# A change to a kernel

A Trainium2 kernel in Tile. Each change is traced through the code before it is run; then its result is given, and at the end why.

## The inputs

From the reference program:

~~~python
D_MODEL = 1024
BATCH = 1
SEQ = 2048
DEPTH = 1
CHUNK = 64
D_MIX = D_MODEL
D_SSM = D_MIX // 2
D_ATT = D_MIX - D_SSM
SSM_GROUP = 16
N_SSM_GROUPS = D_SSM // SSM_GROUP
SSM_STATE = 64
HEAD_DIM = 64
N_HEADS = D_ATT // HEAD_DIM
LEFT_CHUNKS = 8
BAND = (LEFT_CHUNKS + 1) * CHUNK
MAX_REL = 128
D_FF = -(-8 * D_MODEL // (3 * 256)) * 256
D_IN = D_SSM + 3 * D_ATT
EPS = 1e-6
DT_MIN = 1e-3
DT_MAX = 1e-1
kernel_name = "hymba_s5_chunked_attention_block"
_drawn_inputs = setup_inputs
def setup_inputs(seed: int = 0) -> dict:
    key = jax.random.key(seed)
    ks = jax.random.split(key, 24)
    f32 = jnp.float32
    L, G, P, H = DEPTH, N_SSM_GROUPS, SSM_STATE, SSM_GROUP
    def nrm(k, shape, scale):
        return jax.random.normal(k, shape, f32) * scale
    def gain(k, n):
        return 1.0 + 0.05 * jax.random.normal(k, (L, n), f32)
    lam_re = -0.5 + 0.01 * jax.random.normal(ks[3], (L, G, P), f32)
    lam_im = math.pi * jnp.arange(P, dtype=f32)[None, None, :] + 0.01 * jax.random.normal(ks[4], (L, G, P), f32)
    log_dt = jax.random.uniform(ks[5], (L, G), f32, math.log(DT_MIN), math.log(DT_MAX))
    return {
        "x": jax.random.normal(ks[0], (BATCH, SEQ, D_MODEL), f32),
        "norm_mix_g": gain(ks[1], D_MODEL),
        "w_in": nrm(ks[2], (L, D_MODEL, D_IN), D_MODEL ** -0.5),
        "ssm_lam_re": lam_re,
        "ssm_lam_im": lam_im,
        "ssm_log_dt": log_dt,
        "ssm_b_re": nrm(ks[6], (L, G, P, H), (2.0 * H) ** -0.5),
        "ssm_b_im": nrm(ks[7], (L, G, P, H), (2.0 * H) ** -0.5),
        "ssm_c_re": nrm(ks[8], (L, G, H, P), (2.0 * P) ** -0.5),
        "ssm_c_im": nrm(ks[9], (L, G, H, P), (2.0 * P) ** -0.5),
        "ssm_d": nrm(ks[10], (L, G, H), 1.0),
        "ssm_w_glu": nrm(ks[11], (L, D_SSM, D_SSM), D_SSM ** -0.5),
        "ssm_b_glu": nrm(ks[12], (L, D_SSM), 0.02),
        "attn_rel_bias": nrm(ks[13], (L, N_HEADS, 2 * MAX_REL + 1), 0.5),
        "norm_ssm_out_g": gain(ks[14], D_SSM),
        "norm_att_out_g": gain(ks[15], D_ATT),
        "w_out": nrm(ks[16], (L, D_MIX, D_MODEL), D_MIX ** -0.5),
        "norm_ffn_g": gain(ks[17], D_MODEL),
        "w_gate": nrm(ks[18], (L, D_MODEL, D_FF), D_MODEL ** -0.5),
        "w_up": nrm(ks[19], (L, D_MODEL, D_FF), D_MODEL ** -0.5),
        "w_down": nrm(ks[20], (L, D_FF, D_MODEL), D_FF ** -0.5),
        "norm_final_g": 1.0 + 0.05 * jax.random.normal(ks[21], (D_MODEL,), f32),
    }
def setup_inputs(seed=0):
    import zlib
    import numpy as np
    out = dict(_drawn_inputs(seed))
    spreads = {}
    factors = {'ssm_lam_re': 200.0,
     'ssm_b_glu': 8.0,
     'ssm_lam_im': 35.184,
     'ssm_log_dt': 40.232,
     'ssm_b_re': 49.168,
     'ssm_b_im': 49.328,
     'ssm_c_re': 49.432,
     'ssm_c_im': 49.312}
    for name, (base, spread) in spreads.items():
        noise = np.random.default_rng([zlib.crc32(name.encode()), seed]).standard_normal(out[name].shape)
        drawn = base * np.exp(spread * noise) if base else spread * noise
        out[name] = __import__('jax').numpy.asarray(drawn.astype(out[name].dtype))
    for name, factor in factors.items():
        out[name] = (out[name] * factor).astype(out[name].dtype)
    return out
~~~

## The kernel

This version passes the check below. Parts that the changes do not touch are left out, as marked.

~~~python
import math
from contextlib import ExitStack
from itertools import chain, cycle, islice
import concourse.bass as bass
import concourse.tile as tile
from concourse import mybir
from concourse.masks import make_identity
F32 = mybir.dt.float32
F32R = mybir.dt.float32r
I32 = mybir.dt.int32
AF = mybir.ActivationFunctionType
ALU = mybir.AluOpType
AX = mybir.AxisListType
P = 128
SEQ, D = 2048, 1024
KT = D // P
DS = 512
NG, CH, NS = 32, 16, 64
NPR = NG // 2
L = 8
NC = SEQ // L
GB, GP = 4, 2
H, HD = 8, 64
SB = 512
NSB = SEQ // SB
# ... lines 26 to 30 left out
NSMALL = 100
# ... lines 32 to 48 left out
CUT = -8, -2, 2, 7, 13, 19, 24
CUTL = -8, -2, 2, 7, 13, 19, 23
ORDER = "sptf"
PINA = True
YL = 8
YX = 9
X1B = 6
TAIL = (0, 512), (512, 256), (768, 256)
MAGIC = 12582912.0
F2 = NF // 2
SB_, CB_, GB_ = 5, 5, 10
# ... lines 60 to 66 stand in the diff
class Ordered:
    def __init__(self, tc):
        self.tc = tc
    def matmul(self, *a, **b):
        return self.tc.keep_in_program_order(self.tc.nc.tensor.matmul(*a, **b))
    def transpose(self, *a, **b):
        return self.tc.keep_in_program_order(self.tc.nc.tensor.transpose(*a, **b))
class K:
    def __init__(self, tc, io):
        self.tc, self.nc, self.io = tc, tc.nc, io
        self.n = 0
        self.te = Ordered(tc)
        self.ta = self.te if PINA else tc.nc.tensor
    def t(self, pool, tag, shape, dt=F32, **kw):
        self.n += 1
        return pool.tile(list(shape), dt, tag=tag, name=f"{tag}_{self.n}", **kw)
def f32(ap):
    return ap.bitcast(F32)
def newton(k, pool, ps, n, w):
    V = k.nc.vector
    v, f, y, o = (k.t(pool, t, [P, w], bufs=2) for t in ("nv", "nf", "ny", "no"))
    V.tensor_scalar(v[:], ps, 1.0 / n, EPS, op0=ALU.mult, op1=ALU.add)
    V.tensor_copy(f[:], v[:].bitcast(I32))
    V.tensor_scalar(f[:], f[:], -0.5, 1597463007.0, op0=ALU.mult, op1=ALU.add)
    V.tensor_copy(y[:].bitcast(I32), f[:])
    V.tensor_scalar(v[:], v[:], -0.5, None, op0=ALU.mult)
    for a, b in ((y, o), (o, y), (y, o)):
        V.tensor_tensor(f[:], a[:], a[:], op=ALU.mult)
        V.tensor_tensor(f[:], f[:], v[:], op=ALU.mult)
        V.scalar_tensor_tensor(b[:], f[:], 1.5, a[:], op0=ALU.add, op1=ALU.mult)
    return o
def tok_sums(k, te, ps, c, sq):
    for i in range(4):
        te.matmul(ps[:, c + i : c + i + 1], sq[:, i * P : (i + 1) * P], k.ones[:], start=True, stop=True)
def spread(k, te, pb, o, c):
    for i in range(4):
        te.matmul(pb[:, i * P : (i + 1) * P], o[:, c + i : c + i + 1].to_broadcast([P, P]), k.ident[:], start=True, stop=True)
def rstd_steps(k, te, psum, pool, tag, sq, n, out, **kw):
    nt = out.shape[-1] // P
    ps = k.t(psum, *tag, **kw)
    sqs = sq if isinstance(sq, list) else [sq]
    for i in range(nt):
        for m, sq in enumerate(sqs):
            te.matmul(ps[:, i : i + 1], sq[:, i * P : (i + 1) * P], k.ones[:], start=m == 0, stop=m == len(sqs) - 1)
    with k.tc.high_priority():
        o = newton(k, pool, ps[:, :nt], n, nt)
    yield
    pb = k.t(psum, *tag, **kw)
    for i in range(nt):
        te.matmul(pb[:, i * P : (i + 1) * P], o[:, i : i + 1].to_broadcast([P, P]), k.ident[:], start=True, stop=True)
    k.nc.scalar.copy(out, pb[:, : nt * P])
    yield
def mm3(te, out, whi, wlo, xhi, xlo, first, last, **kw):
    te.matmul(out, whi, xhi, start=first, stop=False, **kw)
    te.matmul(out, whi, xlo, start=False, stop=False, **kw)
    te.matmul(out, wlo, xhi, start=False, stop=last, **kw)
def split(k, hi, lo, raw, lo_eng=None):
    nc = k.nc
    return nc.scalar.copy(hi, raw), (lo_eng or nc.gpsimd).tensor_tensor(lo, raw, f32(hi), op=ALU.subtract)
def ssm_prologue(k, ident, S):
    tc, nc, io = k.tc, k.nc, k.io
    V = nc.vector
    with tc.tile_pool(name="pro", bufs=1) as p:
        lr, li, ld = (k.t(p, n, [P, NPR]) for n in ("lr", "li", "ld"))
        nc.gpsimd.dma_start(lr[:], io["lam_re"])
        nc.gpsimd.dma_start(li[:], io["lam_im"])
# ... lines 133 to 139 left out
        ddt = k.t(p, "ddt", [CH, NG])
# ... lines 141 to 143 left out
        small = k.t(p, "small", [P, NSMALL, NPR])
# ... lines 145 to 223 left out
        def cmul(our, oui, xr, xi, yr, yi, shape, neg=False, eng=V, tag="cm"):
# ... lines 225 to 227 left out
            def v(m):
                a = k.t(p, tag + m, [P, w])[:, :n]
                if len(shape) == 3:
                    return a.rearrange("p (a b c) -> p a b c", a=shape[0], b=shape[1])
                return a.rearrange("p (a b) -> p a b", a=shape[0])
            for out, op, y1, y2 in ((our, ops[0], yr, yi), (oui, ops[1], yi, yr)):
                t1, t2 = v("1"), v("2")
                ins = eng.tensor_tensor(t1, xr, y1, op=ALU.mult)
                if n > 256:
                    k.tc.keep_in_program_order(ins)
# ... lines 238 to 244 stand in the diff
                    k.te.transpose(ps[:, c, :], wt[c][:, q].rearrange("p j c -> p (j c)"), ident[:])
                nc.scalar.copy(bst[:, 2 * q : 2 * q + 2].rearrange("p g c n -> p c g n"), ps[:, :2].rearrange("p c (g n) -> p c g n", g=2))
                if q % 2:
                    yield
            nc.gpsimd.dma_start(S["bst"][b_], bst.rearrange("p g c n -> p (g c n)"))
        bbr, bbi = k.t(p, "bbr", [P, NPR, CH]), k.t(p, "bbi", [P, NPR, CH])
        def bc(a, n):
            return a.unsqueeze(2).to_broadcast([P, NPR, n])
        cmul(bbr[:], bbi[:], bc(fr[:], CH), bc(fi[:], CH), br[:], bi[:], [NPR, CH])
        pr, pi = k.t(p, "pr", [P, NPR, 9]), k.t(p, "pi", [P, NPR, 9])
        V.memset(pr[:, :, 0:1], 1.0)
        V.memset(pi[:, :, 0:1], 0.0)
        V.tensor_copy(pr[:, :, 1:2], ar[:].unsqueeze(2))
        V.tensor_copy(pi[:, :, 1:2], ai[:].unsqueeze(2))
        def extend(tr, ti, base, n, **kw):
            def b(a):
                return a[:, :, base : base + 1].to_broadcast([P, NPR, n])
            o = 1 if tr.shape[2] == 9 else 0
            cmul(tr[:, :, base + 1 : base + 1 + n], ti[:, :, base + 1 : base + 1 + n],
                 tr[:, :, o : o + n], ti[:, :, o : o + n], b(tr), b(ti), [NPR, n], **kw)
        extend(pr, pi, 1, 1)
        extend(pr, pi, 2, 2)
        extend(pr, pi, 4, 4)
        def pc(a, qs, n):
            return a[:, qs, :n].unsqueeze(3).to_broadcast([P, 4, n, CH])
        def rc(a, qs):
# ... lines 271 to 282 stand in the diff
            cmul(vt[0], vt[1], pc(pr, qs, 9), pc(pi, qs, 9), cc(cr, qs, 9), cc(ci, qs, 9), [4, 9, CH], neg=True)
            for g2 in range(2):
# ... lines 285 to 296 stand in the diff
        k.tc.keep_in_program_order(G.tensor_copy(a8[:, 0, :, 0:1], pr[:, :, 8:9]))
        G.tensor_copy(a8[:, 1, :, 0:1], pi[:, :, 8:9])
        for b_ in (0, 1, 3):
            extend(a8[:, 0], a8[:, 1], b_, b_ + 1, **kw)
        G.tensor_copy(a8[:, :, :, 8:9], a8[:, :, :, 7:8])
        for b_ in (0, 1, 3):
            extend(a8[:, 0, :, 8:], a8[:, 1, :, 8:], b_, b_ + 1, **kw)
# ... lines 304 to 336 stand in the diff
    tc, nc, io = k.tc, k.nc, k.io
    with ExitStack() as cx:
# ... lines 339 to 344 stand in the diff
        wh, wl = k.t(p1, "wuh", [P, KT, DS], F32R), k.t(p1, "wul", [P, KT, DS], F32R)
        te = k.te
        X, ST, pbs = {}, {}, {}
        def halves(t):
            return [t[:, :SB], t[:, SB:]]
        def operands(b):
            if b % 2 == 0:
                ts = [k.t(aw, f"{n}{q}", [P, SB], F32R)[:] for q in range(KT) for n in ("hi", "lo")]
            else:
                ts = []
                for _ in range(2):
                    ts += halves(k.t(aw, "raw", [P, 1024], F32R, bufs=2)[:])
                w = k.t(aw, "w", [P, 2, 1024], F32R, bufs=WB)
                ts += halves(w[:, 0]) + halves(w[:, 1])
                ts += [k.t(aw, "xt", [P, SB], F32R, bufs=XB)[:] for _ in range(2)]
                ts += [k.t(aw, f"{n}{q}x", [P, SB], F32R)[:] for q in range(DB) for n in ("hi", "lo")]
            return list(zip(ts[::2], ts[1::2]))
        def prep(b, each=None):
            X[b] = operands(b)
            for q in range(KT):
                if each:
                    if q % 2 == 0:
                        xn = next(xns)
                    raw = xn[:, q % 2 * DS : q % 2 * DS + DS]
                    nc.sync.dma_start(raw, io["w_u"][q * P : (q + 1) * P, :])
                    nc.scalar.copy(wh[:, q, :], raw)
                    nc.vector.tensor_tensor(wl[:, q, :], raw, f32(wh[:, q, :]), op=ALU.subtract)
                xt = k.t(p3, "xt", [P, SB])
                nc.sync.dma_start(xt[:], io["xp"][q * P : (q + 1) * P, b * SB : (b + 1) * SB])
# ... lines 374 to 392 stand in the diff
            return a.rearrange("p (j c) -> p j c", j=L)
        def spread_(b):
            ps = k.t(psum2, "pp", [P, SB])
            spread(k, te, ps, ST[b], 0)
            rsn = S["rsn"][:, b * SB : (b + 1) * SB]
            if b == 0:
                nc.scalar.copy(rsn, ps[:])
                pbs[b] = cj(rsn)
            else:
                pb = k.t(p1, "pb", [P, SB])
                nc.scalar.copy(pb[:], ps[:])
                nc.scalar.copy(cj(rsn), jc(pb[:]))
                pbs[b] = jc(pb[:])
        def evac(b, f, ps):
            us = k.t(p3, "us", [P, L, NC // NSB])
            nc.vector.tensor_tensor(us[:], (jc if b else cj)(ps[:]), pbs[b], op=ALU.mult)
            nc.gpsimd.dma_start(S["u"][f * P : (f + 1) * P, b], us[:])
        def group(b, f, pf=False):
            ps = k.t(k.pfs, "pf", [P, SB]) if pf else k.t(psum, "ps", [P, SB])
            for q in range(KT):
                mm(b, f, ps, q)
            return ps
        def finish(b, pss):
            with tc.high_priority():
                spread_(b)
                for f in range(4):
                    evac(b, f, pss[f])
        def long(n):
            for _ in range(n):
                next(pro)
        pro = ssm_prologue(k, ident, S)
        next(pro)
        held = [k.t(psum, "ps", [P, SB]) for _ in range(4)]
        def first(q):
            for f in range(4):
                mm(BLOCKS[0], f, held[f], q)
        xs = [k.t(aw, "w", [P, 2, 1024], bufs=WB) for _ in range(2)]
        xns = cycle([x[:, m] for x in xs for m in range(2)])
        prep(BLOCKS[0], first)
        with tc.high_priority(offset=-LATER):
            next(pro)
        sums(BLOCKS[0])
        for n in range(1, NSB):
# ... lines 436 to 462 stand in the diff
    U = k.t(p, "U", [P, GB, NC])
    def load(out, in_):
        ins = nc.sync.dma_start(out, in_)
        if b == 0:
            k.tc.keep_in_program_order(ins)
    for j in range(L):
        load(U[j * CH : (j + 1) * CH].rearrange("c g (n t) -> c g n t", n=NSB), S["u"].rearrange("(c g) n j t -> c g n j t", c=CH)[:, GB * b : GB * b + GB, :, j])
    gs = slice(GB * b, GB * b + GB)
    bst = k.t(p, "Bst", [P, GB, P])
    load(bst[:].rearrange("p g m -> p (g m)"), S["bst"][b // 2][:, (b % 2) * GB * P : (b % 2 + 1) * GB * P])
    tm = k.t(p, "Tm", [P, GB, P])
    for i in range(L):
        load(tm[i * CH : (i + 1) * CH], S["kt"].rearrange("c g a m -> c g (a m)")[:, gs, P - CH * i : 2 * P - CH * i])
    vm = k.t(p, "Vm", [P, GB, P])
    load(vm[:], S["v"].rearrange("q g c n m -> (c n) (q g) m")[:, gs, CH:])
    for _ in range(YL):
        yield
    X = k.t(p, "X", [P, 2, GP, NC])
    for q in range(GP):
        ps = k.t(psum, "pj", [P, 2, NC], bufs=2)
        for g2 in range(2):
            k.ta.matmul(ps[:, g2, :], bst[:, 2 * q + g2, :], U[:, 2 * q + g2, :], start=True, stop=True)
        for g2 in range(2):
            for c in range(2):
                nc.scalar.copy(X[g2 * NS : (g2 + 1) * NS, c, q, :], ps[c * NS : (c + 1) * NS, g2, :])
        yield
    a8 = S["a8"]
    qs = slice(GP * b, GP * b + GP)
    Xk = X[:].rearrange("p r q (k s) -> p r q k s", s=8)
    Xe = Xk[:, :, :, :, 7].rearrange("p r q (a b) -> p r q a b", b=8)
    def step(dst, src, e, n):
        ar = a8[:, 0, qs, (0, 7, 15)[e]].unsqueeze(1).to_broadcast([P, 2, GP]).unsqueeze(3).to_broadcast([P, 2, GP, n])
        aw = S["sw"][:, e, :, qs].unsqueeze(3).to_broadcast([P, 2, GP, n])
        t = k.t(p, "st1", [P, 2, GP, NC // 8])
        t2 = k.t(p, "st2", [P, 2, GP, NC // 8])
        eng.tensor_tensor(t[:, :, :, :n], src, ar, op=ALU.mult)
        eng.tensor_tensor(t2[:, :, :, :n], src[:, ::-1], aw, op=ALU.mult)
        eng.tensor_tensor(dst, dst, t[:, :, :, :n], op=ALU.add)
        eng.tensor_tensor(dst, dst, t2[:, :, :, :n], op=ALU.add)
    def carry(dst, end, i0, n):
        for c in range(2):
            for e in range(2):
                t = k.t(p, "fx", [P, GP, NC // 8, 7])[:, :, :n]
                pw = a8[:, c if e == 0 else 1 - c, qs, i0 : i0 + 7].unsqueeze(2).to_broadcast([P, GP, n, 7])
                eng.tensor_tensor(t, end[:, e].unsqueeze(3).to_broadcast([P, GP, n, 7]), pw, op=ALU.mult)
# ... lines 508 to 512 left out
    for b_ in range(1, 8):
        step(Xe[:, :, :, :, b_], Xe[:, :, :, :, b_ - 1], 1, 4)
# ... lines 515 to 525 left out
    for g2 in range(2):
        for c in range(2):
            eng.dma_start(XGv[c * NS : (c + 1) * NS, :, g2, 1:], X[g2 * NS : (g2 + 1) * NS, c, :, : NC - 1])
    for _ in range(YX):
# ... lines 530 to 532 left out
        ps = k.t(psum, "pj", [P, 2, NC], bufs=2)
        for g2 in range(2):
# ... lines 535 to 559 left out
def att_phase(k, ident, S, aw, x0, roots):
    tc, nc, io, pfs = k.tc, k.nc, k.io, k.pfs
    with ExitStack() as cx:
        hT, vts, qk, keep = {0: tuple(zip(*x0))}, {}, {}, {}
# ... lines 564 to 578 left out
        def hT_unit(sb, q0=0, q1=KT):
# ... lines 580 to 588 left out
            for q in range(q0, q1):
                yield
                load(q + 2)
                xt = xts[q]
# ... lines 593 to 598 left out
        def qk_unit(sb, pr):
# ... lines 600 to 611 left out
            pss = []
            for c in range(2):
                if c == 0 or not both:
                    cc = range(2) if both else (c,)
                    pss += [k.t(pfs, "pf", [P, 512]) for _ in cc]
                    for q in range(KT):
                        cs = slice(q * P, (q + 1) * P)
                        for m in cc:
                            wh, wl = ws[m]
                            mm3(k.ta, pss[m][:], wh[:, cs], wl[:, cs], hi[q], lo[q], q == 0, q == KT - 1)
# ... lines 622 to 625 left out
                ps = pss[c]
                if sb == 0:
                    t = k.t(aa, "yt", [P, SB]) if pr else k.t(aw, "xt", [P, SB], bufs=XB)
                    nc.vector.tensor_tensor(t[:], ps[:], S["rsn"][:, :SB], op=ALU.mult)
                    ps = t
                for hh in range(2):
                    q2h, q2l, k2 = ts[hh]
                    a = slice(hh * 64, hh * 64 + 64)
                    o = slice(64 - hh * 64, 128 - hh * 64)
# ... lines 635 to 639 left out
                    else:
                        nc.scalar.copy(k2[a, -SB:], ps[a, :])
                        nc.vector.tensor_tensor(k2[o, -SB:], ps[a, :], f32(k2[a, -SB:]), op=ALU.subtract)
                        if sb < NSB - 1:
# ... lines 644 to 646 left out
        def v_unit(sb, fh):
            ws = [load_w(sb, 8 + 2 * r + fh) for r in range(2)]
            yield
            for i in range(4):
                vts[4 * sb + i, fh] = k.t(pv, f"v{fh}", [P, H // 2, 2 * HD], F32R)
            hi, lo = hT[sb]
            for i in range(4):
                ps = k.t(pfs, "pf", [P, 256])
                ic = slice(i * P, (i + 1) * P)
                for q in range(KT):
                    cs = slice((q % 4) * 256, (q % 4 + 1) * 256)
# ... lines 658 to 665 left out
                        keep_w(8 + 2 * r + fh)
                vt = vts[4 * sb + i, fh]
                pv3 = ps[:].rearrange("p (h d) -> p h d", h=4)
                if sb == 0:
                    r = roots()[:, i : i + 1]
                    nc.scalar.activation(vt[:, :, :HD], pv3, AF.Copy, scale=r)
                    nc.vector.scalar_tensor_tensor(vt[:, :, HD:], pv3, r, f32(vt[:, :, :HD]), op0=ALU.mult, op1=ALU.subtract)
                else:
                    nc.scalar.copy(vt[:, :, :HD], pv3)
                    nc.vector.tensor_tensor(vt[:, :, HD:], pv3, f32(vt[:, :, :HD]), op=ALU.subtract)
                yield
# ... lines 677 to 687 stand in the diff
            if qp == 0:
                hd = st_head[sb, h] = Head()
                hd.nb = nbs.pop(h) if nbs else load_nb(h)
                hd.s = {}
                hd.p = None
            hd = st_head[sb, h]
            if qp == 2 and (sb, h) < (NSB - 1, H - 1):
                nbs[(h + 1) % H] = load_nb((h + 1) % H)
            q2h, q2l, k2 = qk[sb, pr][hh]
            k0 = max(qp, 4) if sb == 0 else qp
# ... lines 698 to 700 left out
            ps = k.t(psum2, "sc", [P, 2, 512])
            for c in range(nch):
                c0 = k0 * P + c * half + k2.shape[1] - 2 * SB
                cols = slice(c0, c0 + half)
                for n, q2 in ((0, q2h), (1, q2l)):
                    k.ta.matmul(ps[:, c, :half], q2[:, qp * P : (qp + 1) * P], k2[:, cols], start=n == 0, stop=n == 1)
            s = k.t(aa, "s", [P, 640], bufs=3)
            mn = k.t(aa, "mn", [P, 1], bufs=4)
            if (hh, qp) == (0, 0):
                sums[sb, pr] = k.t(aa, "sm", [P, 2, 4], bufs=3)
            nc.vector.tensor_tensor_reduce(
                s[:, :nk].rearrange("p (a b) -> p a b", a=nch), ps[:, :nch, :half],
                hd.nb[:, nk - 1 :: -1].rearrange("p (a b) -> p a b", a=nch), 1.0, 3e38, ALU.add, ALU.min, mn[:])
            nc.scalar.activation(s[:, :nk], s[:, :nk], AF.Exp, bias=mn[:], scale=-1.0, accum_out=sums[sb, pr][:, hh, qp : qp + 1])
            hd.s[qp] = s, k0
        def transp(st):
            sb, pr, hh, qp = st
            hd = st_head[sb, 2 * pr + hh]
            if qp == 0:
                hd.p = k.t(aa, "pth", [P, 5, 4, P], F32R), k.t(aa, "ptl", [P, 5, 4, P], F32R)
# ... lines 721 to 723 left out
            for kb in range(k0, qp + 5):
                k.ta.transpose(pt[:, kb % 5, :], s[:, (kb - k0) * P : (kb - k0 + 1) * P], ident[:])
            runs = [(0, 5)] if sb else ([(4, 5)] if qp == 0 else [(4, 5), (0, qp)])
            for a, b in runs:
                nc.scalar.copy(pth[:, a:b, qp, :], pt[:, a:b, :])
                nc.vector.tensor_tensor(ptl[:, a:b, qp, :], pt[:, a:b, :], f32(pth[:, a:b, qp, :]), op=ALU.subtract)
        def pv_head(st):
            sb, pr, hh, _ = st
            h = 2 * pr + hh
            pth, ptl = st_head[sb, h].p
            if hh == 0:
                yas[sb, pr] = k.t(aa, "ya", [P, SB])
            if hh == 1:
                rs = k.t(aa, "rs", [P, 2, 4], bufs=2)
                nc.vector.reciprocal(rs[:], sums[sb, pr][:])
                rb = rbs[sb, pr] = k.t(aa, "rb", [P, 4, 2, HD])
                nc.scalar.copy(rb[:], rs[:].rearrange("p h i -> p i h").unsqueeze(3).to_broadcast([P, 4, 2, HD]))
# ... lines 741 to 743 left out
            for n, kb in enumerate(kbs):
                a, b = max(0, kb - 4), min(3, kb) + 1
                vt = vts[4 * (sb - 1) + kb, h // 4][:, h % 4, :]
                for m, px in ((0, pth), (1, ptl)):
                    k.ta.matmul(yp[:, a * P : b * P], vt, px[:, kb % 5, a:b, :].rearrange("p a b -> p (a b)"),
                                     start=n == 0 and m == 0, stop=n == len(kbs) - 1 and m == 1)
            yt = k.t(aa, "yt", [P, SB])
            nc.scalar.copy(yt[:64], yp[64:128, :])
            nc.vector.tensor_tensor(ya[hh * 64 : hh * 64 + 64, :], yp[0:64, :], yt[:64], op=ALU.add)
        def pv_scale(st):
            sb, pr, _, _ = st
            ya, rb = yas[sb, pr], rbs.pop((sb, pr))
            pb = k.t(psum, "pj", [P, 512], bufs=2)
            for i in range(4):
                k.ta.matmul(pb[:, i * P : (i + 1) * P], rb[:, i].rearrange("p h d -> p (h d)"), ident[:], start=True, stop=True)
            nc.vector.tensor_tensor(ya[:], ya[:], pb[:], op=ALU.mult)
            nc.sync.dma_start(S["ya"][sb, pr * P : (pr + 1) * P, :], ya[:])
        st_head, yas, sums, rbs = {}, {}, {}, {}
        steps = [(sb, pr, hh, qp) for sb in range(NSB) for pr in range(4) for hh in range(2) for qp in range(4)]
        first = qk_unit(0, 0)
        next(first)
        pro = yield
        pps = k.pro_psum = tc.alloc_tile_pool(name="apro", bufs=6, space=bass.MemoryType.PSUM, reuse_waits="tile")
        next(pro)
        for n, _ in enumerate(first):
            for _ in range(PRO[n]):
                next(pro, None)
        v0 = v_unit(0, 0)
        next(v0)
        for _ in pro:
            pass
# ... lines 775 to 780 stand in the diff
        units = []
        for sb in range(NSB):
            g0 = sb * 32
            C = CUT if sb < NSB - 1 else CUTL
            if sb > 0:
                if DB:
                    units.append(Unit(hT_unit(sb, 0, DB), 2 + DB, g0 + HTA[0], g0 + HTA[1], 2))
                units += [Unit(hT_unit(sb, DB), 2 + KT - DB, g0 + HTS[0], g0 + HTS[1], HTP), Unit(qk_unit(sb, 0), QK_N, g0 + C[0], g0 + C[1], 3, light=LIGHT)]
            units.append(Unit(v_unit(sb, 0), V_N, g0 + C[1], g0 + C[2], 2, light=LIGHT) if sb else Unit(v0, V_N, *V0, done=1))
            units += [ Unit(qk_unit(sb, 1), QK_N, g0 + C[2], g0 + C[3], 2, light=LIGHT),
                      Unit(qk_unit(sb, 2), QK_N, g0 + C[3], g0 + C[4], 2, light=LIGHT), Unit(v_unit(sb, 1), V_N, g0 + C[4], g0 + C[5], 2, light=LIGHT),
                      Unit(qk_unit(sb, 3), QK_N, g0 + C[5], g0 + C[6], 2, light=LIGHT)]
        for b in range(NG // GB):
            units.append(Unit(ssm_unit(k, sp, psum, S, b, k.ssm_eng), SSM_N, 2 + int(SW * b), 2 + int(SW * (b + 1)), light=SL))
        N = len(steps)
        for s in range(N + LAG + 2):
            if s == OPEN:
                aw.release()
                mix = mix_phase(k, S, lambda: k.t(pfs, "pf", [P, 512]))
# ... lines 800 to 817 left out
def mix_phase(k, S, bank):
    tc, nc, io = k.tc, k.nc, k.io
    te = k.te
    with ExitStack() as cx:
        rx = ExitStack()
        my = rx.enter_context(tc.tile_pool(name="my", reuse_waits="tile", bufs=1, side="right"))
        mz = rx.enter_context(tc.tile_pool(name="mz", reuse_waits="tile", bufs=1, side="right"))
        gs, ga, bg = (k.t(mz, n, [P, 4]) for n in ("gs", "ga", "bg"))
        nc.sync.dma_start(gs[:], io["g_ssm"])
        nc.sync.dma_start(ga[:], io["g_att"])
        nc.sync.dma_start(bg[:], io["b_glu"])
        BIG = ("big", [P, 1024])
        W, Wg = {}, {}
        def load_wg():
            for q in range(4):
                wgh, wgl = Wg[q] = k.t(my, f"wgh{q}", [P, DS], F32R), k.t(my, f"wgl{q}", [P, DS], F32R)
                raw = k.t(mz, "sg", [P, DS], bufs=SGB)
                nc.sync.dma_start(raw[:], io["w_glu"][q * P : (q + 1) * P, :])
                split(k, wgh[:], wgl[:], raw[:], nc.vector)
        def load_wo(n, pool, tag, **kw):
            raw = k.t(pool, tag, [P, 1024], **kw)
            nc.sync.dma_start(raw[:], io["w_out"][QS[n] * P : (QS[n] + 1) * P, :])
            return raw
        def split_wo(raws):
            for n, q in enumerate(QS):
                W[q] = k.t(mx, f"woh{q}", [P, D], F32R), k.t(mx, f"wol{q}", [P, D], F32R)
                raw = raws[n] if n < len(raws) else load_wo(n, wr, "xt")
                split(k, W[q][0][:], W[q][1][:], raw[:], nc.vector if n % 2 else nc.gpsimd)
        def squares(src):
            sq = k.t(mz, "sq", [P, SB], bufs=2)
# ... lines 848 to 858 left out
        def load(sb, one=False):
# ... lines 860 to 881 left out
        def glu(b, bank, late=False):
# ... lines 883 to 925 left out
        def w_out(sb, b, i):
# ... lines 927 to 929 left out
            rows = slice(i * P, (i + 2) * P)
            xt = k.t(wr, "xt", [P, 1024], bufs=2)
# ... lines 932 to 966 left out
        mw = rx.enter_context(tc.tile_pool(name="mw", reuse_waits="tile", bufs=2, side="right"))
        wr = rx.enter_context(tc.tile_pool(name="wr", reuse_waits="tile", bufs=2, side="right"))
# ... lines 969 to 971 left out
        for _ in range(PY):
            yield
        for n, _ in enumerate(glu(b, bank, True)):
# ... lines 975 to 982 left out
        for _ in range(PZ):
# ... lines 984 to 988 left out
        for n, _ in enumerate(glu(nxt, bk, True)):
# ... lines 990 to 999 left out
        for sb in range(NSB):
# ... lines 1001 to 1014 left out
            for n in range(4):
# ... lines 1016 to 1028 left out
                if (sb, n) == (NSB - 1, 1):
                    rx.close()
                    k.ga1 = tc.alloc_tile_pool(name="ga1", reuse_waits="tile", bufs=1, side="right")
                    k.gr = tc.alloc_tile_pool(name="gr", reuse_waits="tile", bufs=2, side="right")
                    wr = cx.enter_context(tc.tile_pool(name="wr2", reuse_waits="tile", bufs=2, side="right"))
# ... lines 1034 to 1052 left out
def weight_steps(k, S, tile, tile1):
    nc = k.nc
    V = nc.vector
# ... lines 1056 to 1074 left out
    def second(f):
        a11, _, a12, _, s1 = st.pop(f)
# ... lines 1077 to 1083 left out
def pre_steps(k, S, hf, tile, deep, tile1=None):
    nc = k.nc
    V = nc.vector
# ... lines 1087 to 1104 left out
        V.tensor_tensor(t, b12, b11, op=ALU.subtract)
        put(q, T1, t)
        V.tensor_tensor(b12, b22, b12, op=ALU.subtract)
# ... lines 1108 to 1111 left out
        V.tensor_tensor(b22, b22, t, op=ALU.subtract)
        put(q, T2, b22)
        V.tensor_tensor(b21, b21, b22, op=ALU.subtract)
# ... lines 1115 to 1133 left out
def gate_up_phase(k, S):
    tc, nc, io = k.tc, k.nc, k.io
    V, te = nc.vector, k.te
    with ExitStack() as cx:
        ga = cx.enter_context(tc.tile_pool(name="ga", reuse_waits="tile", bufs=1, side="right"))
        gp = cx.enter_context(tc.tile_pool(name="gp", reuse_waits="tile", bufs=4))
        g2 = cx.enter_context(tc.tile_pool(name="g2", reuse_waits="tile", bufs=2))
        gb = cx.enter_context(tc.tile_pool(name="gb", reuse_waits="tile", bufs=1))
        psum = {n: cx.enter_context(tc.tile_pool(name=f"gps{n}", bufs=b, space=bass.MemoryType.PSUM, reuse_waits="tile")) for n, b in (("W", 2), ("X", 3), ("Y", 3))}
# ... lines 1143 to 1194 left out
        before = None
        tiles = (lambda: k.t(gp, "px", [P, 512])), (lambda: k.t(gb, "S", [P, 512], bufs=SB_))
        pre = chain(pre_steps(k, S, 1, tiles[0], False, tiles[1]), weight_steps(k, S, *tiles))
        for hf in range(2):
            hT = build(k, S, 1, k.ga1, EARLY) if hf else k.hT
            hT.update(build(k, S, hf, ga, LATE))
            for f in range(F2):
                gs = {}
# ... lines 1203 to 1247 left out
def down_phase(k, S):
    tc, nc, io = k.tc, k.nc, k.io
    V, te = nc.vector, k.te
    with ExitStack() as cx:
        fa = cx.enter_context(tc.tile_pool(name="fa", reuse_waits="tile", bufs=1))
        a0, r1, r2, a1 = (cx.enter_context(tc.tile_pool(name=n, reuse_waits="tile", bufs=b, side="right")) for n, b in (("a0", 1), ("r1", 4), ("r2", 6), ("a1", 1)))
        ring = cycle((r1,) * 4 + (r2,) * 6)
        dx, dy = (cx.enter_context(tc.tile_pool(name=n, bufs=4, space=bass.MemoryType.PSUM, reuse_waits="tile")) for n in ("dx", "dy"))
        def bank(pool):
            return k.t(pool, "ps", [P, 512])
        def operand(src, lo_eng, early=False):
# ... lines 1259 to 1265 left out
        def group(hf, f0, g, acc, early):
            fs = slice(f0, f0 + g)
            x, y = [bank(dx) for _ in range(4)], None
            for n, on_x, first, r, c in ((B11, 1, 1, 0, 0), (T1, 0, 1, 1, 1), (T2, 1, 0, 0, 1), (B22, 0, 0, 0, 1), (T3, 1, 0, 1, 1), (B21, 0, 1, 0, 0), (T4, 1, 0, 1, 0)):
                h = operand(S["hq"][hf, fs, n], V, early and n in (B11, T1))
                w = operand(S["wc"][fs, n], None, early and n in (B11, T1))
                if n == B11 and f0 == 0:
                    load_acc(hf, acc)
                if not on_x and first:
                    y = [bank(dy) for _ in range(4)]
                for i, ps in enumerate(x if on_x else y):
                    for f in range(g):
                        ic = slice(i * P, (i + 1) * P)
                        mm3(te, ps[:], w[0][:, f, ic], w[1][:, f, ic], h[0][:, f], h[1][:, f], first == 1 and f == 0, f == g - 1, skip_group_check=True)
                    a = acc[i + 4 * r][:, c * 512 : (c + 1) * 512]
                    V.tensor_tensor(a, a, ps[:], op=ALU.add)
# ... lines 1282 to 1286 left out
        def down(hs, ds, tiles, acc, t0, tn, end):
            pss = [bank(dy if tiles[0] else dx) for _ in tiles]
# ... lines 1289 to 1296 left out
        class End:
            def __init__(self, hf, acc, t0, tn):
                self.acc, self.n, self.ts, self.out = acc, tn, slice(t0, t0 + tn), slice(hf * HALF + t0, hf * HALF + t0 + tn)
                self.sa = []
            def square(self, i):
                n, m = self.n, (i + 1) % 2 if self.n <= 256 and i > 1 else 0
                if i == 0 or i == 1 and n <= 256:
                    self.sa.append(k.t(fa, "sb", [P, 256]) if i else k.t(k.mf, "sa", [P, 512], bufs=2))
                    nc.scalar.activation(self.sa[i][:, :n], self.acc[i][:, self.ts], AF.Square)
                else:
                    t = k.t(fa, "sg", [P, 512], bufs=2)
                    nc.scalar.activation(t[:, :n], self.acc[i][:, self.ts], AF.Square)
                    (nc.gpsimd if m else nc.vector).tensor_tensor(self.sa[m][:, :n], self.sa[m][:, :n], t[:, :n], op=ALU.add)
            def sums(self):
                self.rs = k.t(fa, "rs", [P, 512])
                self.r = rstd_steps(k, k.te, dy, fa, ("ps", [P, 512]), self.sa, D, self.rs[:, : self.n])
                next(self.r)
                for i in ON_POOL:
                    v = self.acc[i][:, self.ts]
                    nc.scalar.activation(v, v, AF.Copy, scale=k.go[:, i : i + 1])
            def products(self):
                next(self.r)
                for i, a in enumerate(self.acc):
# ... lines 1320 to 1324 left out
                    nc.sync.dma_start(io["out"][i * P : (i + 1) * P, self.out], a[:, self.ts])
        ends = []
        for hf in range(2):
            acc = []
            f0 = 0
            for n, g in enumerate(DGROUPS[hf]):
                group(hf, f0, g, acc, (hf, n) == (0, 0))
                f0 += g
                if n in (0, 1):
                    for e in ends:
                        (e.sums, e.products)[n]()
# ... lines 1336 to 1342 left out
        for t0, tn in TAIL:
            if t0 == 512:
                last.sums()
            e = End(1, acc, t0, tn)
            for i in (0, 4):
                down(hs, ds, range(i, i + 4), acc, t0, tn, e)
                if t0 > 512 and i == 0:
                    last.sums()
# ... lines 1351 to 1353 left out
        last.sums()
        last.products()
def block_kernel(tc, io, phases="pusamf"):
    nc = tc.nc
    k = K(tc, io)
    k.ssm_eng, k.wlo_eng = nc.gpsimd, nc.vector
    with ExitStack() as cx:
        dram = cx.enter_context(tc.tile_pool(name="dram", bufs=1, space=bass.MemoryType.DRAM))
        cp = cx.enter_context(tc.tile_pool(name="const", bufs=1))
        k.t(cx.enter_context(tc.tile_pool(name="edge", bufs=1, side="right")), "edge", [P, 56])
        def pp():
            return tc.tile_pool(name="psum", bufs=4, space=bass.MemoryType.PSUM, reuse_waits="tile")
# ... lines 1366 to 1376 stand in the diff
        ident = k.t(cp, "ident", [P, P])
        make_identity(nc, ident)
        k.ident = ident
        k.ones = k.t(cp, "ones", [P, 1])
        nc.vector.memset(k.ones[:], 1.0)
        k.gm, k.gf, k.go = (k.t(cp, n, [P, KT]) for n in ("g_mix", "g_ffn", "g_final"))
        for n, g in (("g_mix", k.gm), ("g_ffn", k.gf), ("g_final", k.go)):
            nc.sync.dma_start(g[:], io[n])
        S["rsn"] = k.t(cp, "rsn", [P, SEQ])
        with tc.tile_pool(name="nbp", bufs=1) as p:
            nbt = k.t(p, "nbt", [H, 768])
            nc.sync.dma_start(nbt[:], io["rel_bias"])
            nc.vector.tensor_scalar(nbt[:], nbt[:], -1.0, None, op0=ALU.mult)
            nc.sync.dma_start(S["nb"][:], nbt[:])
# ... lines 1391 to 1396 stand in the diff
                for _ in att:
                    pass
        with tc.tile_pool(name="mf", reuse_waits="tile", bufs=1) as mf:
            with pp() as psum, tc.tile_pool(name="mx", reuse_waits="tile", bufs=1) as mx:
                k.psum, k.mf, k.mx = psum, mf, mx
                for _ in mix:
                    pass
            gate_up_phase(k, S)
            down_phase(k, S)
    return k
def layout(inputs):
    import numpy as np
    a = {n: np.ascontiguousarray(v) for n, v in inputs.items()}
    def pairs(v):
        return np.ascontiguousarray(v.reshape(NPR, 2, NS, -1).transpose(1, 2, 0, 3).reshape(P, NPR, -1))
    def cols(v):
        return np.ascontiguousarray(v.reshape(-1, P).T)
    def blocks(v, r, c):
        v = v.reshape(v.shape[0] // r, r // P, P, -1, c).transpose(0, 3, 2, 1, 4)
        return v.reshape(-1, P, r // P * c)
# ... lines 1417 to 1423 stand in the diff
        "g_ssm": cols(a["norm_ssm_out_g"][0]), "g_att": cols(a["norm_att_out_g"][0]), "b_glu": cols(a["ssm_b_glu"][0]),
        "lam_re": pairs(a["ssm_lam_re"][0])[:, :, 0], "lam_im": pairs(a["ssm_lam_im"][0])[:, :, 0],
        "log_dt": pairs(np.repeat(a["ssm_log_dt"][0][:, None], NS, 1))[:, :, 0],
        "b_re": pairs(a["ssm_b_re"][0]), "b_im": pairs(a["ssm_b_im"][0]),
        "c_re": pairs(a["ssm_c_re"][0].transpose(0, 2, 1)), "c_im": pairs(a["ssm_c_im"][0].transpose(0, 2, 1)),
        "ssm_d": a["ssm_d"][0].T,
        "rel_bias": np.pad(a["attn_rel_bias"][0][:, ::-1], ((0, 0), (0, 511)), mode="edge"),
    }
    return {n: np.ascontiguousarray(v) for n, v in r.items()}
def kernel(**inputs):
# ... lines 1434 to 1437 left out
    arrays, io = {}, {}
    for name, a in layout(inputs).items():
        arrays[f"in_{name}"] = a
        io[name] = nc.dram_tensor(f"in_{name}", a.shape, mybir.dt.from_np(a.dtype), kind="ExternalInput").ap()
    io["out"] = nc.dram_tensor("out", (D, SEQ), F32, kind="ExternalOutput").ap()
    with tile.TileContext(nc) as tc:
        block_kernel(tc, io)
    r = run_bass_kernel_spmd(nc, [arrays], core_ids=[0])
    return np.ascontiguousarray(r.results[0]["out"].T)[None]
~~~

## The check

Each version is built for the chip and then run in the instruction-level simulator with its race detector on. The run must end, and the outputs must be finite and agree with the reference within bounds. A version can fail by a data race, a semaphore race, a deadlock, NaN or inf, wrong values, a read of memory that it has not written, or a refusal by the build. The simulator fills memory that was never written with NaN and refuses most reads of bytes that still belong to an earlier tile. Tile gives a tile its slot at its first write; tiles of one tag take their slots in the order in which the code first writes them, while other ready work may be reordered; a deadlock over slots is found when the kernel is built.

## Change 1, to the kernel above

~~~diff
--- before.py
+++ after.py
@@ -60,7 +60,8 @@
 DG = 3
 DGROUPS = (3, 3, 3, 2), (3, 3, 3)
 LATER = 230
-LONG = 1, 3, 2
+VO, WI, TA = range(3)
+LONGS = ((VO, 0),), ((VO, 1),), ((TA, 0), (VO, 2)), ((TA, 1), (VO, 3)), ((TA, 2), (WI, 0)), ((TA, 3), (WI, 1)), ((WI, 2),), ((WI, 3),)
 BLOCKS = 1, 2, 3, 0
 FBANKS = (), (0, 1), (2, 3), ()
 TAILF = 9, 10, 20, 21
@@ -238,7 +239,7 @@
                 eng.tensor_tensor(t2, xi, y2, op=ALU.mult)
                 eng.tensor_tensor(out, t1, t2, op=op)
         def transposes(b_, wt):
-            bst = k.t(p, "v" if b_ > 1 else "vg", [P, 9 if b_ > 1 else 8, 2, NS], bufs=2)[:, :8]
+            bst = (k.t(p, "v", [P, 9, 2, NS], bufs=2) if b_ < 2 else k.t(p, ("bc", "small")[b_ - 2], [P, 8, 2, NS]))[:, :8]
             for q in range(4):
                 ps = k.t(k.pro_psum, "pp", [P, 512])[:].rearrange("p (a b) -> p a b", a=4)
                 for c in range(2):
@@ -271,12 +272,29 @@
             return a[:, qs, L - 1 :: -1].unsqueeze(3).to_broadcast([P, 4, L, CH])
         def cc(a, qs, n):
             return a[:, qs].unsqueeze(2).to_broadcast([P, 4, n, CH])
-        for g2 in range(2):
-            for c, bt in ((0, bbr), (1, bbi)):
-                nc.gpsimd.dma_start(S["bb"][:, g2, c].rearrange("q n m -> n q m"), bt[g2 * NS : (g2 + 1) * NS])
+        dm = k.t(p, "dm", [CH, NG, CH])
+        V.tensor_tensor(dm[:], ident[:CH, :CH].unsqueeze(1).to_broadcast([CH, NG, CH]),
+                        ddt[:].unsqueeze(2).to_broadcast([CH, NG, CH]), op=ALU.mult)
         yield
-        wts = []
+        kt = k.t(p, "kt", [CH, 8, P], bufs=2)
+        nc.gpsimd.memset(kt[:], 0.0)
         for b_ in range(4):
+            nc.gpsimd.dma_start(S["kt"][:, 8 * b_ : 8 * b_ + 8, 0], kt[:])
+        vts, wts = [], []
+        def taps(b_):
+            kt = k.t(p, "kt", [CH, 8, P], bufs=2)
+            gs = slice(8 * b_, 8 * b_ + 8)
+            pss = [k.t(k.pro_psum, "pp", [P, 512])[:].rearrange("p (a b) -> p a b", a=4) for _ in range(2)]
+            for q in range(4):
+                for c, bt in enumerate((bbr, bbi)):
+                    for g2, ps in enumerate(pss):
+                        rows = slice(g2 * NS, (g2 + 1) * NS)
+                        k.te.matmul(ps[:CH, q, :], bt[rows, 4 * b_ + q, :], vts[b_][c][rows, q, :L, :].rearrange("p k c -> p (k c)"), start=c == 0, stop=c == 1)
+            for g2, ps in enumerate(pss):
+                nc.scalar.copy(kt[:, g2::2, :], ps[:CH])
+            V.tensor_tensor(kt[:, :, :CH], kt[:, :, :CH], dm[:, gs], op=ALU.add)
+            nc.gpsimd.dma_start(S["kt"][:, gs, 1], kt[:])
+        def outputs(b_):
             qs = slice(4 * b_, 4 * b_ + 4)
             vp = k.t(p, "v", [P, 2, 4, 9, CH], bufs=2)
             vt = [vp[:, i] for i in range(2)]
@@ -285,12 +303,15 @@
                 for c in range(2):
                     nc.gpsimd.dma_start(S["v"][qs, g2, c].rearrange("q n m -> n q m"),
                                       vt[c][g2 * NS : (g2 + 1) * NS].rearrange("n q k c -> n q (k c)"))
-            yield
-        for b_ in range(4):
+            vts.append(vt)
+        def inputs(b_):
             qs = slice(4 * b_, 4 * b_ + 4)
             wt = [k.t(p, f"wt{i}", [P, 4, L, CH], bufs=4) for i in range(2)]
             cmul(wt[0][:], wt[1][:], rc(pr, qs), rc(pi, qs), cc(bbr, qs, L), cc(bbi, qs, L), [4, L, CH])
             wts.append(wt)
+        for make in LONGS:
+            for m, b_ in make:
+                (outputs, inputs, taps)[m](b_)
             yield
         a8 = S["a8"]
         G, kw = nc.gpsimd, dict(eng=nc.gpsimd, tag="cp")
@@ -304,33 +325,7 @@
         for n, e in enumerate((0, 7, 15)):
             G.tensor_scalar(S["sw"][:, n, 0, :], a8[:, 1, :, e], -1.0, None, op0=ALU.mult)
             G.tensor_copy(S["sw"][:, n, 1, :], a8[:, 1, :, e])
-        kt = k.t(p, "kt", [CH, 8, P], bufs=2)
-        nc.gpsimd.memset(kt[:], 0.0)
-        for b_ in range(4):
-            nc.gpsimd.dma_start(S["kt"][:, 8 * b_ : 8 * b_ + 8, 0], kt[:])
-        bb = k.t(p, "bbg", [P, NG, CH])
-        nc.sync.dma_start(bb[:], S["bb"].rearrange("q g c n m -> (c n) (q g) m"))
-        dm = k.t(p, "cm1", [P, 576])[:CH, : NG * CH].rearrange("c (g m) -> c g m", g=NG)
-        V.tensor_tensor(dm, ident[:CH, :CH].unsqueeze(1).to_broadcast([CH, NG, CH]),
-                        ddt[:].unsqueeze(2).to_broadcast([CH, NG, CH]), op=ALU.mult)
-        vgs = []
-        for b_ in range(4):
-            vgs.append(k.t(p, "vg", [P, 8, P], bufs=2)[:] if b_ < 2 else k.t(p, "v", [P, 9, P], bufs=2)[:, :8])
-            nc.sync.dma_start(vgs[b_], S["v"].rearrange("q g c n m -> (c n) (q g) m")[:, 8 * b_ : 8 * b_ + 8, :P])
-        for b_ in range(4):
-            gs = slice(8 * b_, 8 * b_ + 8)
-            vg = vgs[b_]
-            kt = k.t(p, "kt", [CH, 8, P], bufs=2) if b_ < 2 else k.t(p, ("bc", "small")[b_ - 2], [CH, 8, P])
-            if b_ == 0:
-                yield
-            for g0 in (0, 4):
-                ps = k.t(k.pro_psum, "pp", [P, 512])[:].rearrange("p (a b) -> p a b", a=4)
-                for g in range(4):
-                    k.te.matmul(ps[:CH, g, :], bb[:, 8 * b_ + g0 + g, :], vg[:, g0 + g, :], start=True, stop=True)
-                nc.scalar.copy(kt[:, g0 : g0 + 4, :], ps[:CH])
-                yield
-            V.tensor_tensor(kt[:, :, :CH], kt[:, :, :CH], dm[:, gs], op=ALU.add)
-            nc.gpsimd.dma_start(S["kt"][:, gs, 1], kt[:])
+        yield
         for b_ in range(4):
             yield from transposes(b_, wts[b_])
 def u_phase(k, ident, S, aw):
@@ -339,6 +334,7 @@
         p1 = cx.enter_context(tc.tile_pool(name="u1", side="right", bufs=1))
         p2 = cx.enter_context(tc.tile_pool(name="u2", side="right", bufs=2))
         p3 = cx.enter_context(tc.tile_pool(name="u3", side="right", bufs=4))
+        p4 = cx.enter_context(tc.tile_pool(name="u4", side="right", bufs=2))
         psum = cx.enter_context(tc.tile_pool(name="ups", bufs=4, space=bass.MemoryType.PSUM, reuse_waits="tile"))
         psum2 = cx.enter_context(tc.tile_pool(name="ups2", bufs=2, space=bass.MemoryType.PSUM, reuse_waits="tile"))
         k.pro_psum = psum2
@@ -374,19 +370,22 @@
                 hi, lo = X[b][q]
                 nc.scalar.activation(hi, xt[:], AF.Copy, scale=k.gm[:, q : q + 1])
                 nc.vector.scalar_tensor_tensor(lo, xt[:], k.gm[:, q : q + 1], f32(hi), op0=ALU.mult, op1=ALU.subtract)
+                sq = k.t(p4, "sq" if q else "sa", [P, SB])
+                nc.scalar.activation(sq[:], xt[:], AF.Square)
+                if q:
+                    nc.gpsimd.tensor_tensor(ST[b][:], ST[b][:], sq[:], op=ALU.add)
+                else:
+                    ST[b] = sq
                 if each:
                     each(q)
-            ST[b] = ss = k.t(p2, "ss", [P, 4])
-            for i in range(4):
-                xn = next(xns)
-                nc.sync.dma_start(xn, io["x"][b * SB + i * P : b * SB + (i + 1) * P])
-                nc.scalar.activation(xn, xn, AF.Square, accum_out=ss[:, i : i + 1])
         def mm(b, f, ps, q):
             fs = slice(f * P, (f + 1) * P)
             mm3(te, ps[:], wh[:, q, fs], wl[:, q, fs], *X[b][q], q == 0, q == KT - 1)
         def sums(b):
+            ps = k.t(psum2, "pp", [P, SB])
+            tok_sums(k, te, ps, 0, ST[b])
             with tc.high_priority():
-                ST[b] = newton(k, p2 if b else aw, ST[b][:], D, 4)
+                ST[b] = newton(k, p2 if b else aw, ps[:, :4], D, 4)
         def cj(a):
             return a.rearrange("p (c j) -> p j c", j=L)
         def jc(a):
@@ -436,27 +435,35 @@
             last, b = BLOCKS[n - 1 : n + 1]
             prep(b)
             if n == 1:
-                corner = k.t(p1, "corner", [64, 64])
-                nc.gpsimd.memset(corner[:], 1e30)
-                nc.sync.dma_start(S["nbm"][:], bass.AP(S["nb"].tensor, S["nb"].offset + 1, [[768, H], [1, P], [1, 640]]))
-            if n == 3:
-                for m in range(2):
-                    corners = nc.sync.dma_start(S["nbm"][:, m * 64 : m * 64 + 64, m * 576 : m * 576 + 64].rearrange("h p c -> p h c"), corner[:].unsqueeze(1).to_broadcast([64, H, 64]))
-                    tc.keep_in_program_order(corners)
+                bias_corners(k, S["nba"])
+                bias_rows(k, S, 0, S["nba"])
             pf = FBANKS[n]
             now = [group(b, 0, 0 in pf)]
             finish(last, held)
-            long(LONG[n - 1])
+            long(1)
             if n == NSB - 1:
                 att = att_phase(k, ident, S, aw, X[b], lambda: ST[b])
                 next(att)
-                long(1)
-            now += [group(b, f, f in pf) for f in (1, 2)]
-            sums(b)
+            for f in (1, 2):
+                now.append(group(b, f, f in pf))
+                if n > 1:
+                    long(1)
+            if n == NSB - 1:
+                sums(b)
             held = now + [group(b, 3, 3 in pf)]
+            if n < NSB - 1:
+                sums(b)
         finish(b, held)
-        long(7 - sum(LONG))
+        long(1)
     return pro, att
+def bias_corners(k, nb):
+    for m in range(2):
+        k.nc.gpsimd.memset(nb[m * 64 : m * 64 + 64, m * 576 : m * 576 + 64], 1e30)
+def bias_rows(k, S, h, nb):
+    src = bass.AP(S["nb"].tensor, S["nb"].offset + h * 768 + 65, [[1, 64], [1, 576]])
+    k.nc.sync.dma_start(nb[:64, 64:], src)
+    k.nc.sync.dma_start(nb[64:, :576], src)
+    return nb
 def ssm_unit(k, p, psum, S, b, eng):
     nc = k.nc
     F = GB * CH
@@ -677,11 +684,9 @@
         V_N = 1 + 4 * 4
         class Head:
             pass
-        nbs = {}
+        nbs = {0: S["nba"]}
         def load_nb(h):
-            nb = k.t(aa, "nb", [P, 640], bufs=2)
-            nc.sync.dma_start(nb[:], S["nbm"][h])
-            return nb
+            return bias_rows(k, S, h, nbt[h % 2])
         def scores(st):
             sb, pr, hh, qp = st
             h = 2 * pr + hh
@@ -775,6 +780,8 @@
         pps.release()
         pv = cx.enter_context(tc.tile_pool(name="av", reuse_waits="tile", bufs=8))
         aa = cx.enter_context(tc.tile_pool(name="aa", reuse_waits="tile", bufs=1))
+        nbt = S["nba"], k.t(aa, "nbb", [P, 640])
+        bias_corners(k, nbt[1])
         sp = tc.alloc_tile_pool(name="ssm", reuse_waits="tile", bufs=1)
         psum = cx.enter_context(tc.tile_pool(name="aps", bufs=1, space=bass.MemoryType.PSUM, reuse_waits="tile"))
         psum2 = cx.enter_context(tc.tile_pool(name="aps2", bufs=1, space=bass.MemoryType.PSUM, reuse_waits="tile"))
@@ -1366,11 +1373,11 @@
         S = {
             "u": k.t(dram, "u", [DS, NSB, L, NC // NSB]), "y": k.t(dram, "y", [DS, L, NC]),
             "ya": k.t(dram, "ya_s", [NSB, DS, SB]), "x1": k.t(dram, "x1", [D, SEQ]),
-            "k": k.t(dram, "ks", [2, H, P, SB]), "nbm": k.t(dram, "nbms", [H, P, 640]), "nb": k.t(dram, "nbs", [H, 768]),
+            "k": k.t(dram, "ks", [2, H, P, SB]), "nb": k.t(dram, "nbs", [H, 768]),
             "bst": k.t(dram, "bsts", [4, P, 8 * P]), "v": k.t(dram, "vs", [NPR, 2, 2, NS, 9 * CH]),
             "hc": k.t(dram, "hc", [2, 7, P, 4, 512]), "h": k.t(dram, "hs", [4, P, HALF]), "ws": k.t(dram, "wss", [12, P, 2, 1024]),
             "hq": k.t(dram, "hq", [2, F2, 7, P, 512]), "wc": k.t(dram, "wc", [F2, 7, P, 512]), "wt": k.t(dram, "wt", [4, P, HALF]),
-            "bb": k.t(dram, "bbs", [NPR, 2, 2, NS, CH]), "kt": k.t(dram, "kts", [CH, NG, 2, P]),
+            "kt": k.t(dram, "kts", [CH, NG, 2, P]),
         }
         k.psum = None
         k.names = {n: a.tensor.name for n, a in S.items()}
@@ -1391,6 +1398,7 @@
         with tc.tile_pool(name="powers", bufs=1) as p:
             S["a8"] = k.t(p, "a8", [P, 2, NPR, 16])
             S["sw"] = k.t(p, "sw", [P, 3, 2, NPR])
+            S["nba"] = k.t(p, "nba", [P, 640])
             with tc.tile_pool(name="apf", bufs=2, space=bass.MemoryType.PSUM, reuse_waits="tile") as k.pfs:
                 pro, att = u_phase(k, ident, S, tc.alloc_tile_pool(name="aw", reuse_waits="tile", bufs=1, side="right"))
                 mix = att.send(pro)
@@ -1417,7 +1425,7 @@
     x = a["x"][0].copy()
     x[SB:] = x[SB:].reshape(-1, SB // L, L, D).transpose(0, 2, 1, 3).reshape(-1, D)
     r = {
-        "x": x, "xt": a["x"][0].T, "xp": x.T, "w_u": a["w_in"][0][:, :DS].reshape(D, NG, CH).transpose(0, 2, 1).reshape(D, DS),
+        "xt": a["x"][0].T, "xp": x.T, "w_u": a["w_in"][0][:, :DS].reshape(D, NG, CH).transpose(0, 2, 1).reshape(D, DS),
         "w_qk": blocks(a["w_in"][0][:, DS : 3 * DS], D, P), "w_v": blocks(a["w_in"][0][:, 3 * DS :], D // 2, 256), "w_glu": a["ssm_w_glu"][0], "w_out": a["w_out"][0],
         "w_gate": blocks(a["w_gate"][0], D, P), "w_up": blocks(a["w_up"][0], D, P), "w_down": a["w_down"][0],
         "g_mix": cols(a["norm_mix_g"][0]), "g_ffn": cols(a["norm_ffn_g"][0]), "g_final": cols(a["norm_final_g"]),
~~~

### Trace

1. Hunks in order.
- Constants: `LONG` becomes `LONGS`, eight steps of (VO, WI, TA).
- `transposes`: `bst` takes tag "v" for b_ 0 and 1, then "bc" and "small".
- Prologue: the DRAM round trip through `S["bb"]` goes. `dm` gets its own tag, the zero `kt` moves up, and `taps` contracts from SBUF into two "pp" banks.
- The old taps block and its sync loads go; one `yield` stays.
- `u_phase`: pool `u4` (tags "sa", "sq"); squares come from `xt`; `sums` uses `tok_sums` into "pp"; `corner` and `nbm` go; the `long` calls are respread.
- `bias_corners` and `bias_rows` are new; attention uses `nba` and `nbb` in place of tag "nb".
- DRAM `nbm` and `bb` and input `x` are removed.

2. Does the generator stay in step? `next(pro)` runs once, then again under `high_priority(offset=-LATER)`, which stops at the `yield` after `dm`. Then long(1) at n=1, 1+2 at n=2, 1+2 at n=3, and a last long(1) make 8. `LONGS` has 8 entries and one `yield` each. The next resume is `next(pro)` in `att_phase`, after `k.pro_psum` becomes `apro`; it runs the a8 part to the single `yield`. Transposes follow with 8 yields; `next(pro, None)` tolerates exhaustion and `for _ in pro` drains the rest. All taps therefore run while `psum2` is open.

3. Tag "v", bufs=2. VO0 takes slot 0, VO1 slot 1. Step 3 is TA0 then VO2, so VO2 reuses VO0's slot after TA0's matmul reads are recorded; step 4 is TA1, VO3. TA2 and TA3 read VO2 and VO3 before `bst` 0 and 1 claim the slots. Each `vts[b_]` is read before its successor's first write. Sizes: 2·4·9·16 = 1152 elements against 9·2·64 = 1152, the same.

4. "bc" and "small" for `bst` 2 and 3: 8·2·64·4 = 4096 bytes, what the removed `kt` [CH, 8, P] took there. "small" is 100·16·4 = 6400. The lines that fill "bc" are left out. These claims come after every `outputs`, `inputs` and a8 instruction in the code, later than the removed claims did.

5. `taps` indices. `bt[rows, 4 * b_ + q, :]` is [64, 16] and `vts[b_][c][rows, q, :L, :]` is [64, 128], both starting at partition 0 or both at 64. The output is [16, 128]. The old contraction ran over (c n) for group 2·pair + g2; the sum over c with start at c=0 and stop at c=1 is the same sum. Local group is 2q+g2, and `kt[:, g2::2, :]` puts q at 2q+g2. b_=0, q=0, g2=1 gives group 1; b_=3, q=3, g2=1 gives 31. Correct.

6. Do the accumulations clash in PSUM? Order in bank ps0: q0 c0 start, q0 c1, q1 c0 start. The Trainium skill's PSUM page says `first_mm` clears bits over the whole 2 KiB bank on the written quadrants, not data. Each q group is finished before the next start, so nothing is lost. Row tiles 0 and 64 are different, and that page forbids different row tiles in one bank at once; `for g2, ps in enumerate(pss)` gives each its own [P, 512] tile, exactly one bank. A later tenant of a bank waits for the `nc.scalar.copy` that empties it.

7. Slots of "pp": two, and `taps` wants both. Could another tile sit between ps0 and ps1? `k.te` and `te` keep PE program order and the two first writes are adjacent. Earlier tenants, `sums` and `spread_`, are freed by newton's first instruction and by an ACT copy, neither waiting on a later tap. The tap's ACT copy needs a `kt` slot: zero, TA0, TA1 reusing zero's slot after its four DMAs, TA2 reusing TA0's after its add and DMA. None of these needs later PE work, so no cycle appears.

8. `dm` reads `ddt` and `ident`. `ident` is made before `u_phase`; `ddt` is filled in left-out lines ahead of this point and the fill cannot be seen. Shapes [16, 32, 16], then `dm[:, gs]` [16, 8, 16] against `kt[:, :, :CH]`: equal. Zero `kt` goes to index 0 and taps to index 1 of `S["kt"]`, covering all groups.

9. Norm sums. q=0 makes "sa", q=1..7 make "sq" and Pool adds in place; all are SBUF, legal for Pool, same partitions. `tok_sums` gives column i = sum over features for tokens iP+p; `xp` is the transpose of the same permuted `x` that was loaded before, so token order agrees with `spread` and `roots()`. Four start=True columns in a bank only clear bits; none accumulates. newton reads `ps[:, :4]`, one PSUM input. `sums(last)` precedes every `finish(last)`; for the final block it precedes group 3. `roots` is only called in `v_unit`, which runs after that. "sa" has two slots and at most two live blocks.

10. Bias. Old value at (p, c): nb[1+p+c]. New, rows 0–63, c=64+j: 65+p+j. Rows 64–127, r=p−64, c=j: 65+r+j = 1+p+c. Highest index 65+63+575 = 703 < 768. The corners cover rows 0–63 columns 0–63 and rows 64–127 columns 576–639, so all 640 columns of every row are written, once, before head 0.

11. Does reusing two fixed tiles break a head? Head 0 uses `nba`; at its qp=2 the load for head 1 goes to `nbb`. Head 1's qp=2 loads head 2 into `nba`, after all four of head 0's scores were traced, so the write-after-read is tracked. Head 7 holds `nbb` and prefetches 0 into `nba`. Corners are never overwritten. `nbt` is assigned before any `scores` call.

12. Removed names: `S["nbm"]`, `S["bb"]` and `io["x"]` have no reader in the printed lines; left-out lines cannot be judged. `k.names` is built from the reduced dictionary.

13. Space in `u_phase`: +8192 for `u4` and +2560 for `nba`, +2048 for `dm`; −8192 for "vg", −2048 for "bbg", about −300 for `corner` and "ss". Net about +2.2 KiB; the total cannot be formed. In attention the two bias tiles balance the old two.

14. No fault was found. The riskiest new access is the pair of row-tiled accumulations in `taps`, closed by the separate banks of `pss` and by c running inside q; next is the reuse of the "v" slots, where the order in `LONGS` has each tile read before its successor's first write. What remains is the unseen space margin and unseen readers of removed names. The forecast is a pass.

Verdict before the run: it passes the check (chance of passing: 83 in 100).

### Result

The version passed the check. It also gave the right result on a Trainium2 chip.

## Why change 1 passed

A near version failed with a data race:

~~~text
PsumBankConflict: PSUM bank conflict (core 0): PE WRITE(pp_188_901) and the earlier PE WRITE(pp_188_901) both use PSUM bank 6, partitions 0-31, and nothing orders them: the earlier instruction is PE instruction #258 and engine PE is only synchronized with PE instructions through #204. PSUM collision: two Tensor Engine matmuls from different row tiles (stationary operands at SBUF partitions 0 and 64, tiling mode 64x32) write the same PSUM bank quadrant (partitions 0-15 and 0-15) without ordering. The PE array runs different row tiles of one tiling mode concurrently; on trn2 this is NRT error 1004 (PSUM_COLLISION) at 4 or more fp32 columns per matmul and silently wrong sums at 1-2 columns.
[cut]
~~~

From that version to this one:

~~~diff
--- before.py
+++ after.py
@@ -285,11 +285,12 @@
             kt = k.t(p, "kt", [CH, 8, P], bufs=2)
             gs = slice(8 * b_, 8 * b_ + 8)
-            for g0 in (0, 4):
-                ps = k.t(k.pro_psum, "pp", [P, 512])[:].rearrange("p (a b) -> p a b", a=4)
-                for g in range(g0, g0 + 4):
-                    rows = slice(g % 2 * NS, (g % 2 + 1) * NS)
-                    for c, bt in enumerate((bbr, bbi)):
-                        k.te.matmul(ps[:CH, g - g0, :], bt[rows, 4 * b_ + g // 2, :], vts[b_][c][rows, g // 2, :L, :].rearrange("p k c -> p (k c)"), start=c == 0, stop=c == 1)
-                nc.scalar.copy(kt[:, g0 : g0 + 4, :], ps[:CH])
+            pss = [k.t(k.pro_psum, "pp", [P, 512])[:].rearrange("p (a b) -> p a b", a=4) for _ in range(2)]
+            for q in range(4):
+                for c, bt in enumerate((bbr, bbi)):
+                    for g2, ps in enumerate(pss):
+                        rows = slice(g2 * NS, (g2 + 1) * NS)
+                        k.te.matmul(ps[:CH, q, :], bt[rows, 4 * b_ + q, :], vts[b_][c][rows, q, :L, :].rearrange("p k c -> p (k c)"), start=c == 0, stop=c == 1)
+            for g2, ps in enumerate(pss):
+                nc.scalar.copy(kt[:, g2::2, :], ps[:CH])
             V.tensor_tensor(kt[:, :, :CH], kt[:, :, :CH], dm[:, gs], op=ALU.add)
             nc.gpsimd.dma_start(S["kt"][:, gs, 1], kt[:])
~~~

The new taps contract over 64 rows at a time, so each `matmul` has its stationary operand at SBUF partition 0 or 64. Those are different row tiles, and both outputs land on partitions 0-15, one quadrant. The deciding rule is on the PSUM page of the Trainium skill and in the message: matmuls from different row tiles may not write the same bank and quadrant at the same time. PE queue order does not prevent that.

The line that keeps it right is `pss = [k.t(k.pro_psum, "pp", [P, 512])... for _ in range(2)]`, paired with `for g2, ps in enumerate(pss)`. Each tile is 2048 bytes per partition, one bank. All `g2 = 0` writes go to one bank and all `g2 = 1` writes to the other. Within a bank each group has `c == 0` start it and `c == 1` end it before the next `q`. `kt[:, g2::2, :]` restores the group order.

The near version took one `ps` per `g0` and chose `rows` by `g % 2`, so even and odd groups shared a bank. The message shows two PE writes to `pp_188_901`, bank 6, rows 0 and 64; the pair is likely an even group and the neighbouring odd one. Each writes 128 columns, so by the message that version would raise error 1004 on a chip (not run).

The trace in hindsight. Step 6 decided it: it named the row tiles and the separate banks before the near version's message was known.

One step is loose to the point of error. Step 10, "all 640 columns of every row are written, once, before head 0", holds only for the first fill of `nba`. The band of `nbb` is first loaded at head 0's `qp == 2`, still before head 1 reads it, and the 576-column bands are reloaded for later heads.

Steps 4, 8 and 12 rested partly on left-out lines ("bc", `ddt`, readers of removed names), and step 13 on a total that could not be formed. The pass settles all of these for the build and this run.

To carry over. When a contraction is cut into matmuls whose operands start at different SBUF partitions, check that row tiles of one tiling mode write different PSUM banks or quadrants, or are ordered by a wait or an explicit drain, because PE queue order does not keep two row tiles of one tiling mode apart in one bank and quadrant.
